# A change to a kernel

A Trainium2 kernel in raw Bass. Each change is traced through the code before it is run; then its result is given, and at the end why.

## The inputs

From the reference program:

~~~python
D_MODEL = 1024
BATCH = 1
SEQ = 512
DEPTH = 2
GRID_W = 64
CTX_LEN = 256
N_MIXERS = 2
N_GLA_LAYERS = (DEPTH + 1) // 2
N_MLA_LAYERS = DEPTH // 2
EPS = 1e-6
GLA_HEADS = 4
GLA_DK = D_MODEL // 2 // GLA_HEADS
GLA_DV = D_MODEL // GLA_HEADS
GLA_GATE_RANK = 16
GLA_GATE_NORMALIZER = 16.0
GLA_CHUNK = 64
GLA_IN = 2 * GLA_HEADS * GLA_DK + 2 * GLA_HEADS * GLA_DV
MLA_HEADS = 8
MLA_NOPE = 128
MLA_ROPE = 64
MLA_QK = MLA_NOPE + MLA_ROPE
MLA_V = 128
MLA_Q_RANK = 384
MLA_KV_RANK = 256
MLA_DOWN = MLA_Q_RANK + MLA_KV_RANK + MLA_ROPE
ROPE_THETA = 10000.0
ROPE_FREQS = MLA_ROPE // 4
Q_BLOCK = 128
D_FF = 2816
CONV_W = 3
HEAD_DIM = 64
SWA_Q_HEADS = 8
SWA_KV_HEADS = 2
WINDOW = 128
BLOCK = 128
DIFF_HEADS = 4
DIFF_QK_DIM = 64
DIFF_V_DIM = 2 * DIFF_QK_DIM
D_FF_2 = ((8 * D_MODEL // 3 + 127) // 128) * 128
CONV_WIDTH = 3
NEG = -1e30
SWA_Q = SWA_Q_HEADS * HEAD_DIM
SWA_KV = SWA_KV_HEADS * HEAD_DIM
DIFF_Q = DIFF_HEADS * 2 * DIFF_QK_DIM
DIFF_V = DIFF_HEADS * DIFF_V_DIM
def setup_inputs(seed=0):
    out = dict(first_inputs(seed))
    for name, value in second_inputs(seed + 1).items():
        if name != "x":
            out[name + "_2"] = value
    return out
def setup_inputs(seed=0):
    import zlib
    import numpy as np
    out = dict(_drawn_inputs(seed))
    spreads = {}
    factors = {'gla_gate_b': 4.126,
     'gla_out_norm': 4.358,
     'mla_q_lora_norm': 8.0,
     'mla_kv_lora_norm': 3.168,
     'mla_q_norm': 8.0,
     'mla_k_norm': 8.0,
     'ffn_conv_b': 3.029,
     'qn_a_2': 8.0,
     'kn_a_2': 8.0,
     'sink_2': 8.0,
     'qn_b_2': 5.516,
     'kn_b_2': 5.922,
     'lk2_2': 4.175,
     'subln_2': 3.916,
     'g_ffn_2': 3.25,
     'conv_b_2': 4.673}
    for name, (base, spread) in spreads.items():
        noise = np.random.default_rng([zlib.crc32(name.encode()), seed]).standard_normal(out[name].shape)
        drawn = base * np.exp(spread * noise) if base else spread * noise
        out[name] = __import__('jax').numpy.asarray(drawn.astype(out[name].dtype))
    for name, factor in factors.items():
        out[name] = (out[name] * factor).astype(out[name].dtype)
    return out
~~~

## The kernel

This version passes the check below. Parts that the changes do not touch are left out, as marked.

~~~python
from contextlib import ExitStack
import numpy as np
import concourse.bass as bass
from concourse import mybir
F32 = mybir.dt.float32
F32R = mybir.dt.float32r
I32 = mybir.dt.int32
ALU = mybir.AluOpType
ACT = mybir.ActivationFunctionType
AX = mybir.AxisListType
P = 128
D = 1024
DT = D // P
NX, NC_ = 512, 256
NT = NX + NC_
# ... lines 16 to 19 left out
FIRST_RAW = 3
# ... lines 21 to 41 left out
C_ID, C_ONE, C_BLK, C_LAM, C_SEL, C_FIX = 0, 128, 256, 384, 390, 392
# ... lines 43 to 84 left out
        self.sems, self.n, self.passed = sems, {k: 0 for k in sems}, []
    def at(self, name, lag=0, on=None):
        v = self.n[name] - lag
        return (self.sems[on or name], v) if v > 0 else None
    def next(self, name, by=1):
        self.n[name] += by
        return self.at(name)
# ... lines 92 to 190 left out
def laid_out(g):
    x = np.concatenate([g["x"][0], g["ctx"][0]], axis=0)
    return {
# ... lines 194 to 197 left out
        "c_rows": np.ascontiguousarray(np.broadcast_to(np.concatenate([g["c"].reshape(-1), g["c_ctx"].reshape(-1)]), (P, 2048))),
# ... lines 199 to 221 left out
def build(nc, A, out):
    ctx = ExitStack()
    with ctx:
# ... lines 225 to 233 left out
        X = sb("X", [P, DT, NT])
        T = sb("temps", [P, 6, NT])
        SQSUM = sb("square_sum", [P, NT])
        CF = sb("fixed_constants", [P, C_FIX])
# ... lines 238 to 242 left out
        ST = sb("row_stats", [P, 64])
# ... lines 244 to 253 left out
        SINK = v_("sinks", 0, 16)
        ROWS = [k for k, _, _ in weight_tiles()]
# ... lines 256 to 269 left out
        PS = ctx.enter_context(nc.psum_tensor("psum", [P, 8, 512], F32))
# ... lines 271 to 303 left out
        def f_(start, size):
            return AF[:, start:start + size]
        def r_(start, size):
            return AR[:, start:start + size]
        def hi_of(nt):
            return lambda k, a=0, n=None: r_(k * nt + a, n or nt)
        def lo_of(nt):
            return lambda k, a=0, n=None: r_(8 * nt + k * nt + a, n or nt)
        ADA0 = 12288
        def ada_weights(k):
            return f_(ADA0 + k * 2048, 2048)
# ... lines 315 to 319 left out
        def ada_block(b):
            if b < MIX_BLOCKS:
                return f_(MIX0 + b % 4 * 1024, 1024)
            return ADA_IN[:, :] if b % 2 else f_(C_ROWS[1] + 2048, 1024)
# ... lines 324 to 329 left out
        def raw_rows(at, c_at, shift_at, mod, gain):
            return dict(part=lambda k, lo, s: r_(at(k, lo) + (0 if s is SEG_X else c_at), seg_n(s)),
                        row=lambda k, lo: lambda a, n: r_(at(k, lo) + a, n),
                        shift=lambda k, lo: r_(at(k, lo) + shift_at, 2),
                        mod=lambda k: MOD[:, mod + 2 * k:mod + 2 * k + 2] if c_at else MOD[:, mod + 2 * k:mod + 2 * k + 1].broadcast_to([P, 2]),
# ... lines 335 to 338 left out
        def later_rows(gain):
            return dict(part=lambda k, lo, s: r_(RAW0 + 8 * lo * NX + k * NX, NX), shift=None, gain=lambda k, s: gain(k))
        def raw_of(rows, lo):
            return lambda k, a, n: rows["row"](k, lo)(a, n)
        def wide_of(lo):
            return lambda k, a=0, n=NT: r_(NORMAL(8 * lo + k) + a, n)
# ... lines 345 to 353 left out
        def raw_shift(j):
            return ST[:, 48 + 2 * j:50 + 2 * j]
# ... lines 356 to 360 left out
        def halves(ap):
            return ap.rearrange("p (a b) -> p a b", a=2)
        RS = X[:, 0:2, NX:NT]
        SCALED = [ADA_IN[:, 0:NX], ADA_IN[:, NX:2 * NX]]
        QA0, KA0, VA0, QB0, KB0, VB0, PT2, E2 = 8192, 10240, 10752, 11264, 13312, 15360, 17408, 19456
        names = """setup_dma x_in0 x_in1 x_in2 x_in3 x_in4 x_in5 x_in6 x_in7 pc_dma w_in0 w_in1 w_in2 w_in3 w_in4 w_in5 ada_in0 ada_in1 ada_in2 ada_in3 ada_in4 ada_in5 ada_in6 ada_in7 rows_in rows_silu block_in0 block_in1 block_in2 block_in3 late_in0 late_in1 out_dma w2_dma
            vt_in ready act_own dve_own w_hi w_lo lin_done free_a free_v
            tr_done cs_made ada_done ada_turned rows_made mod_made res_sq sq_added sum_done rs_made t_made h_hi h_done
# ... lines 369 to 375 stand in the diff
            if kind == 1:
                return v_("conv_w", l * 132 + tap * 44 + part * FT + half * FH + i)
            return v_("conv_w2", l * 66 + tap * FT + half * FH + i)
        def bias_col(kind, l, part, half, i):
            if kind == 1:
                return v_("conv_b", l * 44 + part * FT + half * FH + i)
            return v_("conv_b2", l * 22 + half * FH + i)
        GLA_ORDER = [[4, 5, 0, 1, 2, 3], [5, 4, 3, 2, 1, 0]]
# ... lines 384 to 415 left out
        LATENTS = ((3, NX, LC0, 384, CNQ0), (2, NT, LC0 + 3 * NX, 256, CN0), (1, NT, LC0 + 3 * NX + 2 * NT, 64, None))
        E1 = [T[:, 2 + n, :] for n in range(4)]
        KV_ROOT, KPE_ROOT, KPE_SQ = (f_(a, NT) for a in (6144, 9216, 8448))
        KV_BUFS = [X[:, 3 * t:3 * t + 3, NX:NT] for t in range(2)]
# ... lines 420 to 422 left out
        DOWN_RS = X[:, 0:3, NX:NT]
# ... lines 424 to 430 left out
        def value_rows(i):
            return f_(MV0 + i % 6 * D + i // 6 * NX, NX)
        def down_latent(m):
            return f_(LC0 + (m * NX if m < 3 else 3 * NX + (m - 3) * NT), NX if m < 3 else NT)
        def down_shift(m):
            return ST[:, 48 + 2 * m:50 + 2 * m]
        MLA_ROPES, ROPES, ROPE_LAG = 5, 13, 4
        MLA_TAILS = 20
        KPE_TURNED = f_(8448, NX)
        ROTATED = [ADA_IN[:, 0:NX], ADA_IN[:, NX:2 * NX]]
# ... lines 441 to 446 stand in the diff
            return max(0, q - 1), min(3, q + 1) - max(0, q - 1) + 1
        block = ctx.enter_context(nc.Block())
        const, weights = A["const"], A["weights"]
        NFIX = [C_FIX + i * PC for i in range(4)]
        @block.sync
        def _(sp):
            C = Counts(sems)
            def load(t):
# ... lines 455 to 460 left out
            for k in range(DT):
                sp.dma_start(X[:, k, :], xt[:, k, :]).then_inc(*C.out(f"x_in{k}", 16))
# ... lines 463 to 476 left out
            sp.dma_start(f_(C_ROWS[0], 2048), A["c_rows"]).then_inc(*C.out("rows_in", 16))
# ... lines 478 to 482 left out
            for t in range(4, N_TILES):
# ... lines 484 to 487 left out
                if t == FFN_T[0] + 3:
                    sp.dma_start(f_(C_ROWS[1], 2048), A["c_rows"]).then_inc(*C.out("rows_in", 16))
# ... lines 490 to 496 left out
            for m in range(DT):
                sp.wait_ge(*C.next("free_v"))
                sp.dma_start(out[:, m * NX:(m + 1) * NX], X[:, m, 0:NX]).then_inc(*C.out("out_dma", 16))
# ... lines 500 to 530 left out
        def _(pe):
            C = Counts(sems)
            ident, ones, blk = CF[:, C_ID:C_ID + P], CF[:, C_ONE:C_ONE + P], CF[:, C_BLK:C_BLK + P]
            mm = pe.matmul
            def linear(n, segs, hi, lo, free, slots, ready=None, between=None, upper=0, inside=None, freed=None):
# ... lines 536 to 541 left out
                n_k = ROWS[tiles[0]]
                for k in range(n_k):
# ... lines 544 to 546 left out
                    for t in tiles:
                        if inside is not None and k == 0:
                            pe.wait_ge(sems["w_lo"], t + 1)
                        for a, (w, x) in enumerate(((w_hi(t), hi), (w_hi(t), lo), (w_lo(t), hi))):
                            for s, m in pieces(segs):
                                last = mm(lin_at(t, segs, slots, upper)[:, s:s + m], w[:, c], x(k, s, m),
                                          start=(k == 0 and a == 0), stop=(k == n_k - 1 and a == 2))
                        if k == n_k - 1:
# ... lines 555 to 559 left out
            def progress(name, n):
                base = C.n[name]
                C.n[name] += n
                return lambda k: (sems[name], base + k + 1)
# ... lines 564 to 674 left out
                def at(d, t):
                    return PS[:, d, t * P:(t + 1) * P] if t < 4 else PS[:, 2, d * 256 + (t - 4) * P:d * 256 + (t - 3) * P]
# ... lines 677 to 743 left out
            def ffn(segs, raw=False):
# ... lines 745 to 751 left out
                else:
# ... lines 753 to 757 left out
                    base = C.n["up_taken"]
                    C.n["up_taken"] += FIRST_RAW
                    for n, count in enumerate((0, 1, 2, 3) if segs is ALL else (0, 0, 3, 3)):
                        freed = (sems["up_taken"], base + count) if count else ()
# ... lines 762 to 767 left out
            class Tail:
                def __init__(self):
                    self.n = 0
                def stage2(self, spec, behind):
# ... lines 772 to 781 left out
                    else:
                        for t in range(width(spec["segs"]) // P):
                            last = pe.transpose(dst[:, t * P:(t + 1) * P], T[:, par, t * P:(t + 1) * P], ident)
# ... lines 785 to 817 left out
            def lin(n, s):
# ... lines 819 to 822 left out
                if s["latent"] == "q":
                    h2, l2 = (lambda k, a, m: r_(CNQ0 + k * NX + a, m)), (lambda k, a, m: r_(CNQ0 + 1536 + k * NX + a, m))
                else:
                    h2, l2 = (lambda k, a, m: r_(CN0 + k * NT + a, m)), (lambda k, a, m: r_(CN0 + 1536 + k * NT + a, m))
# ... lines 827 to 831 left out
            def value_row(i):
# ... lines 833 to 840 left out
                for k in range(2):
                    w = slice(k * NX, (k + 1) * NX)
                    rows_hi, rows_lo = r_(a + k * NT, P), r_(a + 1536 + k * NT, P)
# ... lines 844 to 852 left out
            first = C.n["nm_made"]
            def block_of(n):
                return 2 * (n // 8) + n % 2, n // 2 % 4
            def plain(n):
                h, q = block_of(n)
                if n >= 2:
                    pe.wait_ge(sems["e_made"], n - 1)
                for a, m in ((0, NX), (NX, NC_)):
                    mm(flat(2 + n % 2)[:, a:a + m], f_(QN0 + h * NX + q * P, P), f_(MK0 + h * NT + a, m), start=True, stop=False)
# ... lines 862 to 869 left out
            def turn(n):
                pe.wait_ge(sems["p_made"], n + 1)
                if n:
                    pe.wait_ge(sems["pt_made"], n)
                for t in range(6):
                    last = pe.transpose(flat(0)[:, t * P:(t + 1) * P], E1[n % 4][:, t * P:(t + 1) * P], ident)
                last.then_inc(*C.out("tp_done"))
            def values(n):
                h, q = block_of(n)
                pe.wait_ge(sems["pt_made"], n + 1)
                if q == 0 and h >= 2:
                    pe.wait_ge(sems["y_done"], h - 1)
# ... lines 882 to 884 left out
                if q == 3:
                    last.then_inc(*C.out("pv_done"))
# ... lines 887 to 908 left out
            for name in ("nm_made", "e_made", "p_made", "pt_made"):
                C.n[name] += 32
            residual(ONLY_X, hi_of(NX), lo_of(NX), progress("y_done", 8), 2, 4)
# ... lines 912 to 916 left out
            for l in range(2):
                def sums():
                    norm_sum(ONLY_X)
                    pe.wait_ge(*C.next("lam_in"))
                    mm(PS[:, 5, 0:2], ones, ST[:, 32:34], start=True, stop=True).then_inc(*C.out("lam_sum"))
                first, t0 = C.n["free_a"], C.n["lin_done"]
                tails, turns, normed = C.n["tail_sum"], MLA_ROPES + ROPES * l, MLA_NORMS + 13 * l
                base, fed = C.n["nm_made"], C.n["y_done"]
# ... lines 925 to 929 left out
                def tail(n):
# ... lines 931 to 935 left out
                    else:
                        for t in range(4):
                            last = pe.transpose(PS[:, 0, t * P:(t + 1) * P], T[:, n % 2, t * P:(t + 1) * P], ident)
                    last.then_inc(*C.out("tail_sum"))
                def scores(n):
# ... lines 941 to 943 left out
                    lo_k, n_k = window(q)
# ... lines 945 to 947 left out
                    else:
                        pe.wait_ge(sems["nm_made"], base + n)
                    for hf in range(2):
                        last = mm(PS[:, 4 + hf, 0:n_k * P],
                                  AF[64 * hf:64 * hf + 64, QA0 + j * NX + q * P:QA0 + j * NX + (q + 1) * P],
                                  AF[64 * hf:64 * hf + 64, KA0 + lo_k * P:KA0 + (lo_k + n_k) * P], start=True, stop=True)
                    last.then_inc(*C.out("sc_done"))
                def turn(n):
                    if not 0 <= n < 16:
# ... lines 957 to 969 stand in the diff
                        return
                    j, q = n // 4, n % 4
# ... lines 972 to 980 stand in the diff
                    last.then_inc(*C.out("pv_done"))
                wide = base + 16
                def wide_scores(n):
                    j, q = n // 4, n % 4
                    if q == 0:
                        pe.wait_ge(sems["rope_made"], turns + 10 + j)
                    if n == 0:
                        pe.wait_ge(sems["nm_made"], wide)
                    elif n == 1:
                        pe.wait_ge(sems["pt_made"], wide)
                    else:
                        pe.wait_ge(sems["e_made"], wide + n - 1)
# ... lines 993 to 999 left out
                    def at(k):
                        if n == 0 and k == 3:
                            sums()
                        if p is not None:
                            if k == 0:
                                scores(p)
                            if k == 2:
                                turn(p - 1)
                            if k == 4:
                                values(p - 2)
                                scores(p + 1)
                        if n == 17 and k == 3:
                            wide_scores(0)
                        if n and k == (3 if p is None else 5):
                            tail(n - 1)
                        if n == 17 and k == 6:
                            wide_scores(1)
                        if p is not None:
                            if k == 6:
                                turn(p)
                            if k == 7:
                                values(p - 1)
# ... lines 1022 to 1025 left out
                for name in ("nm_made", "e_made", "p_made", "pt_made"):
                    C.n[name] += 16
                base = C.n["nm_made"]
                def turn(n):
                    pe.wait_ge(sems["p_made"], base + n + 1)
                    if n:
                        pe.wait_ge(sems["pt_made"], base + n)
                    else:
                        taken_from(17)
                    for t in range(4):
                        last = pe.transpose(PS[:, 0, t * P:(t + 1) * P], f_(E2 + n % 4 * 1024 + t * P, P), ident)
                    last.then_inc(*C.out("tp_done"))
                def values(n):
                    j, q = n // 4, n % 4
                    pe.wait_ge(sems["pt_made"], base + n + 1)
                    if j and (j < 3 or q == 0):
                        pe.wait_ge(*C.at("sub_rs"))
                    elif j == 0:
                        pe.wait_ge(sems["y_done"], fed + 4)
# ... lines 1045 to 1047 left out
                    if q == 3:
                        last.then_inc(*C.out("pv_done"))
                def square_sum(j):
                    pe.wait_ge(*C.next("od_made"))
# ... lines 1052 to 1069 left out
                ready = progress("y_done", 4)
# ... lines 1071 to 1073 left out
                after = C.n["lin_done"]
                def last_block(k, t):
                    if k == 0 and t == after:
                        values(15)
                    if k == 0 and t == after + 2:
                        square_sum(3)
                for name in ("nm_made", "e_made", "p_made", "pt_made"):
                    C.n[name] += 16
                residual(ONLY_X, lambda k, a, n: hi2(k + 4, a, n), lambda k, a, n: lo2(k + 4, a, n), progress("y_done", 4), 3, 4, inside=last_block)
                ffn(ONLY_X, True)
        @block.scalar
        def _(act):
            C = Counts(sems)
            eps = CF[:, C_LAM + 5:C_LAM + 6]
            def step(out_, in_, func, signal, after=None, **kw):
                wait(act, after or C.before_last())
                act.activation(out_, in_, func, **kw).then_inc(*C.out(signal))
            def load_set(which):
                act.add_instruction(mybir.InstLoadActFuncSet(name=nc.get_next_instruction_name(), act_func_set_id=which))
            def inverse_root(dst, src, dim, signal):
                step(dst, src, ACT.Ln, "act_own", scale=1.0 / dim, bias=eps)
                step(dst, dst, ACT.Exp, signal, after=C.at("act_own"), scale=-0.5)
            def split_to(last):
                while C.n["w_hi"] <= min(last, N_TILES - 1):
                    t = C.n["w_hi"]
                    act.wait_ge(sems[f"w_in{t % N_IN}"], 16 * (t // N_IN + 1))
                    step(w_hi(t), raw(t), ACT.Copy, "w_hi")
# ... lines 1101 to 1107 left out
            def norm(segs, shift, dim=D, splits=((2, 2),)):
# ... lines 1109 to 1112 left out
                for after, n in splits:
                    if after < 0:
                        split_to(t + n)
                for k in range(DT):
                    act.wait_ge(*C.next("t_made"))
                    for s in segs:
                        step(r_(k * nt + s[0], seg_n(s)), T[:, (0, 1, 3)[k % 3], s[0]:s[1]], ACT.Identity,
                             "h_hi" if s is segs[-1] else "act_own", bias=shift(k, s))
                    for after, n in splits:
                        if after == k:
# ... lines 1123 to 1137 left out
            def factor():
                load_set(LN_EXP_SET)
                act.wait_ge(*C.next("sum_done"))
                inverse_root(RS, halves(PS[:, 4, :]), D, "rs_made")
            def raw_high(m, segs, rows):
                for s in segs:
                    step(rows["part"](m, 0, s), X[:, m, s[0]:s[1]], ACT.Identity,
                         "act_own" if rows["shift"] or s is not segs[-1] else "raw_hi", scale=rows["gain"](m, s), bias=v_("zero"))
                if rows["shift"]:
                    step(rows["shift"](m, 0), rows["mod"](m), ACT.Copy, "raw_hi")
# ... lines 1148 to 1172 left out
            def ffn_up(kind, l, half, segs):
                nt = width(segs)
                for i in range(FH):
                    raw = kind == 2
                    for part in range(2):
# ... lines 1178 to 1182 left out
                        if kind == 1 or part == 0:
# ... lines 1184 to 1197 left out
                            step(T[:, part, 0:nt], src, ACT.Identity, "u_made",
                                 after=C.at("act_own") if half == 0 and 2 * i + part < FIRST_RAW and kind == 1 else None,
# ... lines 1200 to 1225 left out
            def mod_shift(l, kind):
                base = l * 96 + (0 if kind == 0 else 24) * 2
# ... lines 1228 to 1298 left out
            def squared_out():
                for t in range(NTT):
                    scrap = (SQSUM, T[:, 3])[t % 2][:, 512:768]
                    step(scrap, normed_piece(t), ACT.Square, "sq_made", after=C.at("o_taken") if t == 0 else None,
                         accum_out=ST[:, t:t + 1])
            def normed():
                step(ST[:, 8:8 + NTT], ST[:, 0:NTT], ACT.Ln, "act_own", after=C.at("sq_made"), scale=1.0 / 256, bias=eps)
                step(ST[:, 8:8 + NTT], ST[:, 8:8 + NTT], ACT.Exp, "act_own", after=C.at("act_own"), scale=-0.5)
                for t in range(NTT):
                    step(normed_piece(t), normed_piece(t), ACT.Identity, "on_made", after=C.at("act_own") if t == 0 else None,
                         scale=ST[:, 8 + t:9 + t])
# ... lines 1310 to 1342 left out
            def pipeline(specs, slots, latents):
                for n in range(len(specs) + 1):
                    latents(n)
                    if n < len(specs):
# ... lines 1347 to 1351 left out
                        else:
# ... lines 1353 to 1356 left out
                            step(T[:, 2 + par, 0:NX], src, ACT.Copy, "free_a")
# ... lines 1358 to 1368 left out
            def squares(m):
                n_t, nt, base, _, _ = LATENTS[m]
                wait(act, C.at("free_a"))
                for t in range(n_t):
                    step(KPE_SQ if m == 2 else T[:, t, 0:nt], f_(base + t * nt, nt), ACT.Square, "kpe_squared" if m == 2 else "lat_sq")
# ... lines 1374 to 1376 left out
            def latent_high(m):
                n_t, nt, _, _, dst = LATENTS[m]
                for t in range(n_t):
                    act.wait_ge(*C.next("t_made"))
                    if m:
                        step(thirds(r_(dst + t * nt, nt)), KV_BUFS[t], ACT.Copy, "h_hi")
                    else:
                        step(r_(dst + t * nt, nt), T[:, 3 if t % 2 == 0 else 5, 0:nt], ACT.Copy, "h_hi")
# ... lines 1385 to 1394 left out
            def value_row(i):
                act.wait_ge(*value_ready(i))
                step(value_rows(i), value_bank(i), ACT.Copy, "v_even")
# ... lines 1398 to 1414 left out
            SC = float(192) ** -0.5
            def exps(n):
                b = n % 2
                act.wait_ge(*C.next("nm_made"))
                step(E1[n % 4], flat(2 + b), ACT.Exp, "e_made", scale=SC,
                     bias=ST[:, 16 * b + 1:16 * b + 2], accum_out=ST[:, 16 * b + 2:16 * b + 3])
            def turned(n):
                act.wait_ge(*C.next("tp_done"))
                step(PT1[n % 4], flat(0), ACT.Copy, "pt_made")
            def outputs(h):
                act.wait_ge(*C.next("pv_done"))
                step(r_(h * NX, NX), PS[:, 2 + h % 2, :], ACT.Copy, "y_hi")
# ... lines 1427 to 1434 left out
            for p in range(18):
                for s in (2 * p, 2 * p + 1):
# ... lines 1437 to 1440 left out
                    if p > 4 and p % 4 == 1:
                        outputs(2 * (p // 4 - 1) + s % 2)
# ... lines 1443 to 1445 left out
            SC = 0.125
            for l in range(2):
# ... lines 1448 to 1452 left out
                def squared(n):
# ... lines 1454 to 1456 left out
                    step(T[:, n % 2, 0:NX], T[:, 2 + n % 2, 0:NX], ACT.Square if specs[n]["kind"] == "norm" else ACT.Copy, "free_a")
# ... lines 1458 to 1464 left out
                def exps(n):
# ... lines 1466 to 1468 left out
                    act.wait_ge(*C.next("nm_made"))
                    for hf in range(2):
                        e = f_(E2 + q * 1024 + hf * w, w)
                        step(e, e, ACT.Exp, "act_own", scale=SC, bias=ST[:, 16 * q + 4 + hf:16 * q + 5 + hf],
                             accum_out=ST[:, 16 * q + 8 + hf:16 * q + 9 + hf])
                    step(ST[:, 16 * q + 10:16 * q + 12], ST[:, 16 * q + 6:16 * q + 8], ACT.Exp, "e_made")
                def turned(n):
                    if not 0 <= n < 16:
                        return
# ... lines 1478 to 1486 stand in the diff
                    for c in range(2):
                        step(f_(E2 + q * 1024 + c * NX, NX), PS[:, 4 + 2 * (n % 2) + c, :], ACT.Exp,
                             "e_made" if c else "act_own", scale=SC, bias=ST[:, 16 * q + 4 + c:16 * q + 5 + c],
                             accum_out=ST[:, 16 * q + 8 + c:16 * q + 9 + c])
# ... lines 1491 to 1508 stand in the diff
                outputs(3)
                C.n["tail_made"] += 18
                C.n["tail_sum"] += 18
                def turned(n):
                    act.wait_ge(*C.next("tp_done"))
                    step(PTB[:, :, n % 4 * P:(n % 4 + 1) * P], PS[:, 0, :].rearrange("p (t q) -> p t q", q=P),
                         ACT.Copy, "pt_made")
                def taken(j):
                    act.wait_ge(*C.next("pv_done"))
                    if j == 3:
                        step(T[:, 1, 0:NX], PS[:, 2, :], ACT.Square, "od_made")
                    step(T[:, 0, 0:NX], PS[:, 2, :], ACT.Copy, "act_own")
                    if j < 3:
                        step(T[:, 1, 0:NX], PS[:, 2, :], ACT.Square, "od_made")
# ... lines 1523 to 1525 left out
                def outputs(j):
                    act.wait_ge(*C.next("t_made"))
                    step(r_(j * NX + 4 * NX, NX), T[:, 3, 0:NX], ACT.Copy, "y_hi")
                for n in range(16):
# ... lines 1530 to 1539 left out
                    if n > 4 and n % 4 == 3:
                        outputs(n // 4 - 1)
                taken(3)
                rooted(3)
                outputs(3)
# ... lines 1545 to 1547 left out
        def _(dve):
            C = Counts(sems)
            def step(op, signal, *args, after=None, **kw):
                wait(dve, after or C.before_last())
                op(*args, **kw).then_inc(*C.out(signal))
            tt, stt, ts, cp = dve.tensor_tensor, dve.scalar_tensor_tensor, dve.tensor_scalar, dve.tensor_copy
            def split_to(last):
                while C.n["w_lo"] <= min(last, N_TILES - 1):
                    t = C.n["w_lo"]
                    dve.wait_ge(sems["w_hi"], t + 1)
                    step(tt, "w_lo", w_lo(t), raw(t), w_hi(t).bitcast(F32), ALU.subtract)
# ... lines 1559 to 1563 left out
            def up_norm(segs, gain, shift):
# ... lines 1565 to 1568 left out
                def scaled(k):
                    for s in segs:
                        step(stt, "t_made" if s is segs[-1] else "dve_own", T[:, (0, 1, 3)[k % 3], s[0]:s[1]], X[:, k, s[0]:s[1]],
                             gain(k, s), T[:, 2, s[0]:s[1]], ALU.mult, ALU.mult)
                def taken(j):
# ... lines 1574 to 1576 left out
                    step(tt, "up_taken", halves(raw_taken_to(segs, j)), halves(src[:, 0:nt]), halves(T[:, 2, 0:nt]), ALU.mult)
                scaled(0)
                for k in range(DT):
# ... lines 1580 to 1582 left out
                    for s in segs:
                        hi, lo = [wide_of(n)(k, s[0], seg_n(s)) if segs is ALL else (hi_of, lo_of)[n](NX)(k, s[0], seg_n(s)) for n in range(2)]
                        step(stt, "h_done" if s is segs[-1] else "dve_own", lo,
                             T[:, (0, 1, 3)[k % 3], s[0]:s[1]], shift(k, s), hi.bitcast(F32), ALU.add, ALU.subtract)
# ... lines 1587 to 1594 left out
            def raw_low(m, rows, segs):
                dve.wait_ge(*C.next("raw_hi"))
                for s in segs:
                    step(stt, "dve_own" if rows["shift"] or s is not segs[-1] else "raw_done", rows["part"](m, 1, s), X[:, m, s[0]:s[1]],
                         rows["gain"](m, s), rows["part"](m, 0, s).bitcast(F32), ALU.mult, ALU.subtract)
                if rows["shift"]:
                    step(tt, "raw_done", rows["shift"](m, 1), rows["mod"](m), rows["shift"](m, 0).bitcast(F32), ALU.subtract)
            def add_square(m, nt):
# ... lines 1603 to 1605 left out
                step(tt, "sq_added", SQSUM[:, 0:nt], SQSUM[:, 0:nt], T[:, 4 + m % 2, 0:nt], ALU.add, after=C.at("sq_added"))
            def modulation(b):
# ... lines 1608 to 1611 left out
                for s in (1, 0) if rows < 64 else (0,):
                    dst = ada_block(b) if s == 0 else scratch.rearrange("p a n -> p (a n)")[:, 0:1024]
                    step(dve.tensor_tensor_reduce, "dve_own" if s else "mod_made", dst, ada_block(b), f_(C_ROWS[late] + s * 1024, 1024),
# ... lines 1615 to 1619 left out
            def residual(segs, gate, squares, upper=0, rows=None):
                nt = width(segs)
                for m in range(8):
# ... lines 1623 to 1630 left out
                    for s in segs:
                        x = X[:, m, s[0]:s[1]]
                        step(stt, "free_v" if s is segs[-1] else "dve_own", x, lin_at(t, segs, 4, upper)[:, s[0]:s[1]], gate(m, s), x,
# ... lines 1634 to 1645 left out
            def conv(kind, l, half, i, part, segs, src):
                marks = []
                for s in segs:
                    n = seg_n(s)
                    u, b = T[:, part, s[0]:s[1]], src[:, s[0]:s[1]]
                    step(stt, "dve_own", u[:, 1:n], b[:, 0:n - 1], conv_col(kind, l, 0, part, half, i), u[:, 1:n], ALU.mult, ALU.add)
                    marks.append(C.at("dve_own"))
                for s, mark in zip(segs, marks):
                    n = seg_n(s)
                    u, b = T[:, part, s[0]:s[1]], src[:, s[0]:s[1]]
                    step(stt, "free_v" if s is segs[-1] else "dve_own", u[:, 0:n - 1], b[:, 1:n],
                         conv_col(kind, l, 2, part, half, i), u[:, 0:n - 1], ALU.mult, ALU.add, after=mark)
            def ffn_up(kind, l, half, segs):
                nt = width(segs)
                for i in range(FH):
                    raw = kind == 2
                    for part in range(2):
# ... lines 1663 to 1668 left out
                        if raw and part == 0:
                            dve.wait_ge(*C.at("lin_done"))
                            src = SCALED[i % 2]
                            step(tt, "raw_scaled", halves(src), halves(lin_at(t, segs, 4)), RS, ALU.mult)
# ... lines 1673 to 1682 left out
                    if raw:
                        step(tt, "prod_made", halves(T[:, 3, 0:NX]), halves(T[:, 3, 0:NX]), RS, ALU.mult, after=C.at("free_v"))
# ... lines 1685 to 1785 left out
                step(tt, "dve_own", tile_decay(h), chunk[:, :, 0::2], chunk[:, :, 1::2], ALU.mult)
# ... lines 1787 to 1815 left out
            def masked(h, fill):
# ... lines 1817 to 1829 left out
                halves = [T[:, d, :].rearrange("p (a n) -> p a n", a=2) for d in range(2)]
# ... lines 1831 to 1845 left out
            def gated(h):
# ... lines 1847 to 1850 left out
                for v in range(2):
                    if h + 1 < GH:
                        step(tt, "gated", GATED[v], GATED[v], f_(r_tile(h, v), NT), ALU.mult)
                    else:
                        step(stt, "gated", GATED[v], turned(h, v), v_("gla_norm", v), f_(r_tile(h, v), NT), ALU.mult, ALU.mult)
            def low(h, v):
                dve.wait_ge(*C.next("h_hi"))
                step(tt, "h_done", r_(r_tile(h, v), NT), GATED[v], r_(y_tile(h, v), NT).bitcast(F32), ALU.subtract)
# ... lines 1859 to 1868 left out
            for h in range(GH):
# ... lines 1870 to 1886 left out
                else:
                    gated(h - 1)
                    for v in range(2):
                        low(h - 1, v)
            gated(GH - 1)
            for v in range(2):
                low(GH - 1, v)
            residual(ALL, mod_col(0, 16), True, 1, UP_ROWS[ALL])
            ffn(1, 0, ALL, mod_gain(0, 1), mod_col(0, 24), mod_col(0, 40), next_gain=DOWN_ROWS)
            def rotate(dst, key=False):
# ... lines 1897 to 1899 left out
                step(tt, "dve_own", f_(dst, NX), f_(dst, NX), CP[:, PC_COS:PC_COS + NX], ALU.mult)
                step(tt, "rope_made", f_(dst, NX), f_(dst, NX), SQSUM[:, 0:NX], ALU.add, after=C.at("dve_own"))
            def pipeline(specs, latents):
                def tail(n):
# ... lines 1904 to 1907 left out
                    step(stt, "tail_made", f_(s_["dst"], nt), key_buffer(n) if n >= FIRST_KEY else T[:, 2 + n % 2, 0:nt], v_(s_["gain"]),
                         T[:, 4 + n % 2, 0:nt], ALU.mult, ALU.mult)
                for n in range(len(specs) + 1):
                    latents(n)
                    if FIRST_KEY <= n <= LAST_KEY:
# ... lines 1913 to 1915 left out
                        step(cp, "key_taken", key_buffer(n), lin_at(t, ALL, 2), after=C.at("rope_made") if n == FIRST_KEY + 2 else None)
# ... lines 1917 to 1927 left out
            def taken(m):
# ... lines 1929 to 1933 left out
                step(tt, "down_taken" if m < 3 else "dve_own", halves(to[:, 0:NX]), halves(src[:, 0:NX]), DOWN_RS[:, 0:2], ALU.mult)
                if m >= 3:
                    step(tt, "down_taken", to[:, NX:NT], src[:, NX + 2:WIDE], DOWN_RS[:, 2], ALU.mult)
            def latent_sum(m):
                nt, n_t = NX if m == 0 else NT, 3 - m
                dve.wait_ge(*C.next("lat_sq", n_t))
                for t in range(1, n_t):
                    step(tt, "lat_sum" if t == n_t - 1 else "dve_own", SQSUM[:, 0:nt],
                         T[:, 0, 0:nt] if t == 1 else SQSUM[:, 0:nt], T[:, t, 0:nt], ALU.add, after=None if t == 1 else C.at("dve_own"))
            def latent(m):
                n_t, nt, base, _, dst = LATENTS[m]
                dve.wait_ge(*C.next("rs_made"))
                for t in range(n_t):
                    buf = T[:, 3 if t % 2 == 0 else 5, 0:nt]
                    step(stt, "t_made", buf, f_(base + t * nt, nt), v_("q_lora", t), T[:, 4, 0:nt], ALU.mult, ALU.mult)
                    dve.wait_ge(*C.next("h_hi"))
                    a = dst + t * nt
                    step(tt, "cn_done", r_(a + 1536, nt), buf, r_(a, nt).bitcast(F32), ALU.subtract)
            def latents(n):
                _, nt, base, _, dst = LATENTS[1]
                if n == 0:
                    dve.wait_ge(*C.next("rs_made"))
                    for t in range(2):
                        step(stt, "t_made", KV_BUFS[t], thirds(f_(base + t * nt, nt)), v_("kv_lora", t), thirds(KV_ROOT), ALU.mult, ALU.mult)
                if n == 1:
                    dve.wait_ge(*C.next("rs_made"))
                    step(stt, "kpe_made", f_(KPE0, nt), f_(LATENTS[2][2], nt), v_("kn_rope"), KPE_ROOT, ALU.mult, ALU.mult)
                if n == 2:
                    for t in range(2):
                        dve.wait_ge(*C.next("h_hi"))
                        a = dst + t * nt
                        step(tt, "cn_done", thirds(r_(a + 1536, nt)), KV_BUFS[t], thirds(r_(a, nt).bitcast(F32)), ALU.subtract)
# ... lines 1966 to 1984 left out
            SC = float(192) ** -0.5
            def negated_max(n):
# ... lines 1987 to 1989 left out
                step(dve.reduce_max, "dve_own", ST[:, 16 * b:16 * b + 1], flat(2 + b), AX.X)
                step(ts, "nm_made", ST[:, 16 * b + 1:16 * b + 2], ST[:, 16 * b:16 * b + 1], -SC, None, ALU.mult, after=C.at("dve_own"))
            def probs(n):
                b = n % 2
                dve.wait_ge(*C.next("e_made"))
                step(dve.reciprocal, "dve_own", ST[:, 16 * b + 3:16 * b + 4], ST[:, 16 * b + 2:16 * b + 3])
                step(ts, "p_made", E1[n % 4], E1[n % 4], ST[:, 16 * b + 3:16 * b + 4], None, ALU.mult, after=C.at("dve_own"))
            def low(h):
                dve.wait_ge(*C.next("y_hi"))
                step(tt, "y_done", r_(8 * NX + h * NX, NX), PS[:, 2 + h % 2, :], r_(h * NX, NX).bitcast(F32), ALU.subtract)
# ... lines 2000 to 2010 left out
            for p in range(1, 18):
# ... lines 2012 to 2015 left out
                if ended is not None:
                    low(ended)
                if p < 16:
                    probs(2 * p)
                    probs(2 * p + 1)
                if ended is not None:
                    low(ended + 1)
            residual(ONLY_X, mod_col(1, 16), True, 4, UP_ROWS[ONLY_X])
            ffn(1, 1, ONLY_X, mod_gain(1, 1), mod_col(1, 24), mod_col(1, 40), next_gain=later_rows(lambda m: v_("g_attn", m)))
# ... lines 2025 to 2030 stand in the diff
                t0 = ahead()
                dve.wait_ge(*C.next("rs_made"))
                dve.wait_ge(*C.next("lam_exp"))
                step(tt, "dve_own", LAM[:, 2:3], LAM[:, 1:2], LAM[:, 0:1], ALU.subtract)
                step(tt, "dve_own", LAM[:, 3:4], LAM[:, 2:3], CF[:, C_LAM + l:C_LAM + l + 1], ALU.add, after=C.at("dve_own"))
                step(tt, "dve_own", LAM[:, 4:5], v_("subln", l), CF[:, C_LAM + 2 + l:C_LAM + 3 + l], ALU.mult)
                SC = 0.125
                def stats(n):
                    q = n % 4
                    lo_k, w = window(q)
                    w *= P
# ... lines 2042 to 2066 stand in the diff
                    step(tt, "raw_scaled", halves(T[:, 2 + n % 2, 0:NX]), halves(lin_at(t0 + n, ONLY_X, 2, t0)), RS, ALU.mult,
                         after=C.at("tail_made") if n >= 2 else None)
                def tail(n):
                    s_ = specs[n]
                    if s_["kind"] == "norm":
                        dve.wait_ge(*C.next("tail_rs"))
                        step(stt, "tail_made", f_(s_["dst"], NX), T[:, 2 + n % 2, 0:NX], v_(s_["gain"], l), T[:, 4 + n % 2, 0:NX],
                             ALU.mult, ALU.mult)
                    else:
# ... lines 2076 to 2078 left out
                def wide_maxima(n):
                    b, s = n % 2, 16 * (n % 4)
                    dve.wait_ge(*C.next("sc_done"))
                    step(dve.reduce_max, "dve_own", ST[:, s:s + 2], PS[:, 4 + 2 * b:6 + 2 * b, :], AX.X)
                    step(ts, "nm_made", ST[:, s + 4:s + 6], ST[:, s:s + 2], -SC, None, ALU.mult, after=C.at("dve_own"))
                def wide_probs(n):
                    s = 16 * (n % 4)
                    e = [f_(E2 + n % 4 * 1024 + c * NX, NX) for c in range(2)]
                    dve.wait_ge(*C.next("e_made"))
                    step(dve.reciprocal, "dve_own", ST[:, s + 12:s + 14], ST[:, s + 8:s + 10])
                    known = C.at("dve_own")
                    step(ts, "dve_own", e[0], e[0], ST[:, s + 12:s + 13], None, ALU.mult, after=known)
                    step(tt, "dve_own", ST[:, s + 14:s + 15], ST[:, s + 13:s + 14], LAM[:, 3:4], ALU.mult)
                    step(stt, "p_made", e[0], e[1], ST[:, s + 14:s + 15], e[0], ALU.mult, ALU.add, after=C.at("dve_own"))
                for n in range(1, 19):
                    p = band_step(n)
                    if n == 18:
                        wide_maxima(1)
                    scaled(n - 1)
                    if n == 18:
                        wide_probs(0)
                    if p:
                        probs(p - 1)
# ... lines 2102 to 2108 stand in the diff
                        tail(n - 2)
                    if n >= 4 and specs[n - 4].get("rope") is not None:
                        rotate(specs[n - 4]["rope"])
                    if n < BAND:
                        ahead()
                    if p is not None and p < 16:
                        probs(p)
                    if n == 17:
                        wide_maxima(0)
                    if n >= BAND and specs[n - 1]["kind"] != "norm":
                        tail(n - 1)
# ... lines 2120 to 2125 stand in the diff
                    step(stt, "t_made", T[:, 3, 0:NX], T[:, 0, 0:NX], LAM[:, 4:5], T[:, 2, 0:NX], ALU.mult, ALU.mult, after=C.at("y_done"))
                def low(j):
                    dve.wait_ge(*C.next("y_hi"))
                    step(tt, "y_done", r_(j * NX + 12 * NX, NX), T[:, 3, 0:NX], r_(j * NX + 4 * NX, NX).bitcast(F32), ALU.subtract)
                for n in range(16):
                    if n:
                        wide_probs(n)
                    if n + 2 < 16:
                        wide_maxima(n + 2)
                    if n % 2 == 0:
                        t = ahead()
                    else:
                        dve.wait_ge(*C.at("lin_done"))
                        x = X[:, n // 2, 0:NX]
# ... lines 2140 to 2142 left out
                    if n > 4 and n % 4 == 0:
                        low(n // 4 - 2)
                low(2)
                split_to(C.n["lin_done"] + 2)
                scaled_out()
                low(3)
# ... lines 2149 to 2167 left out
~~~

## The check

Each version is built for the chip and then run in the instruction-level simulator with its race detector on. The run must end, and the outputs must be finite and agree with the reference within bounds. A version can fail by a data race, a semaphore race, a deadlock, NaN or inf, wrong values, a read of memory that it has not written, or a refusal by the build. The simulator fills memory that was never written with NaN and refuses most reads of bytes that still belong to an earlier tile. The race detector takes semaphore waits and drains, with what follows from them, as order. Queue order serves between TensorE's matmuls and transposes, except in the row-tile case below; on another engine it does not order a compute instruction's write after an earlier compute instruction's read, whatever the distance. It also counts as data races, when nothing orders them, two engines on one PSUM bank and 32-partition quadrant, reads included; two matmuls from different row tiles of one tiling mode into one bank and quadrant; and two Pool instructions in which different Q7 cores both read or both write the same 16 partitions, the cores being counted from each operand's start partition. A wait on an engine's compute instruction covers its earlier compute instructions. Most reads of SBUF or PSUM bytes last written under another tensor's name are refused, padding included.

## Change 1, to the kernel above

~~~diff
--- before.py
+++ after.py
@@ -369,7 +369,7 @@
             vt_done z_shared z_done z_taken l_made b_made exps_made ends_made ks_made lk_made qk_made q2_made kt_done kt_made sc_done mt_made
             state_done upd o_done o_taken sq_made on_made ot_done ot_taken gated u_made silu_made prod_made act_hi act_ready
             tail_sum tail_rs tail_made rot_in0 rot_in1 kpe_in rope_made down_taken key_taken v_done v_even v_odd up_taken lat_sq lat_sum kpe_squared cn_done kpe_made
-            nm_made e_made p_made tp_done pt_made pv_done y_hi y_done od_made
+            nm_made e_made p_made tp_done pt_made pv_done factor_made y_scaled y_hi y_done od_made
             lam_in lam_sum lam_exp sub_rs zero_made raw_hi raw_done raw_scaled dve_gate""".split()
         sems = {n: ctx.enter_context(nc.semaphore(n)) for n in names}
         def conv_col(kind, l, tap, part, half, i):
@@ -441,6 +441,11 @@
         PT1 = [AF[:, PT0 + i * NT:PT0 + (i + 1) * NT] for i in range(4)]
         PTB = AF[:, PT2:PT2 + 2048].rearrange("p (t q) -> p t q", q=NX)
         BAND = 9
+        SCALED_AFTER = 12
+        NORMED = X[:, 2:4, NX:NT]
+        FACTOR = [f_(E2 + q * 1024 + NX, NX) for q in (0, 3)]
+        def one_over_sums(q):
+            return f_(E2 + (1 + q // 2) * 1024 + 6 * P + q % 2 * P, P)
         def band_step(n):
             return 2 * (n - BAND) if BAND <= n < 18 else None
         def window(q):
@@ -957,13 +962,18 @@
                         return
                     q = n % 4
                     lo_k, n_k = window(q)
-                    pe.wait_ge(sems["p_made"], base + n + 1)
+                    pe.wait_ge(sems["e_made" if n < SCALED_AFTER else "p_made"], base + n + 1)
                     if n:
                         pe.wait_ge(sems["pt_made"], base + n)
                     for hf in range(2):
                         for t in range(n_k):
                             a = E2 + q * 1024 + hf * n_k * P + t * P
                             last = pe.transpose(PS[:, 6 + hf, t * P:(t + 1) * P], f_(a, P), ident)
+                    if 1 <= n <= SCALED_AFTER:
+                        pe.wait_ge(sems["p_made"], base + n)
+                        if n >= 2:
+                            pe.wait_ge(sems["factor_made"], SCALED_AFTER * l + n - 1)
+                        last = pe.transpose(PS[:, 6, 3 * P:4 * P], one_over_sums((n - 1) % 4), ident)
                     last.then_inc(*C.out("tp_done"))
                 def values(n):
                     if not 0 <= n < 16:
@@ -972,9 +982,9 @@
                     lo_k, n_k = window(q)
                     pe.wait_ge(sems["pt_made"], base + n + 1)
                     if q == 0 and j:
-                        pe.wait_ge(sems["y_done"], fed + j)
-                    for hf in range(2):
-                        for t in range(n_k):
+                        pe.wait_ge(sems["y_scaled"], 3 * l + j)
+                    for t in range(n_k):
+                        for hf in range(2):
                             a = PT2 + (q % 2) * 1024 + hf * n_k * P + t * P
                             last = mm(PS[64 * hf:64 * hf + 64, 2, q * P:(q + 1) * P],
                                       f_(VA0 + (lo_k + t) * P + 64 * hf, 64), f_(a, P), start=(t == 0), stop=(t == n_k - 1))
@@ -1478,9 +1488,21 @@
                     w = window(n % 4)[1] * P
                     act.wait_ge(*C.next("tp_done"))
                     step(f_(PT2 + n % 2 * 1024, 2 * w).rearrange("p (h k) -> p h k", h=2), PS[:, 6:8, 0:w], ACT.Copy, "pt_made")
+                C.n["pv_done"] += SCALED_AFTER
+                def factor_copied(n):
+                    j, q = n // 4, n % 4
+                    if not 0 <= n < SCALED_AFTER:
+                        return
+                    if q == 0 and j >= 2:
+                        act.wait_ge(sems["y_scaled"], 3 * l + j - 1)
+                    step(FACTOR[j % 2][:, q * P:(q + 1) * P], PS[:, 6, 3 * P:4 * P], ACT.Copy, "factor_made")
                 def outputs(j):
-                    act.wait_ge(*C.next("pv_done", 4))
-                    step(r_(j * NX, NX), PS[:, 2, :], ACT.Copy, "y_hi")
+                    if j < 3:
+                        act.wait_ge(*C.next("y_scaled"))
+                        step(halves(r_(j * NX, NX)), NORMED, ACT.Copy, "y_hi")
+                    else:
+                        act.wait_ge(*C.next("pv_done", 4))
+                        step(r_(j * NX, NX), PS[:, 2, :], ACT.Copy, "y_hi")
                 def wide_exps(n):
                     q = n % 4
                     act.wait_ge(*C.next("nm_made"))
@@ -1491,18 +1513,20 @@
                 for n in range(1, 18):
                     squared(n - 1)
                     p = band_step(n)
-                    if p is not None and p >= 6 and p % 4 == 2:
-                        outputs((p - 6) // 4)
                     if p is None:
                         tail_root(n - 1)
                     ahead()
                     if p is not None:
                         turned(p - 1)
                         exps(p)
+                        factor_copied(p - 2)
                         tail_root(n - 1)
                     if p is not None:
                         turned(p)
                         exps(p + 1)
+                        factor_copied(p - 1)
+                    if p is not None and p >= 6 and p % 4 == 2:
+                        outputs((p - 6) // 4)
                 wide_exps(0)
                 squared(17)
                 wide_exps(1)
@@ -2025,6 +2049,8 @@
             specs = second_specs(QA0, KA0, VA0, QB0, KB0, VB0)
             one = lambda m, s: G1S[:, 0:1]
             dve.wait_ge(*C.next("pc_dma", 16))
+            C.n["pv_done"] = 8
+            step(ts, "dve_own", SINK, SINK, -1.0, None, ALU.mult)
             for l in range(2):
                 for c in range(2):
                     step(tt, "lam_in" if c else "dve_own", ST[:, 32 + c:33 + c], v_(f"lq{c + 1}", l), v_(f"lk{c + 1}", l), ALU.mult)
@@ -2042,25 +2068,33 @@
                     return f_(E2 + q * 1024, 2 * w).rearrange("p (h k) -> p h k", h=2), 16 * q, w, PC_MASK + (lo_k - q + 1) * P
                 def maxima(n):
                     e, s, w, m = stats(n)
-                    sink = SINK[:, l * 8 + 2 * (n // 4):l * 8 + 2 * (n // 4) + 2]
+                    neg_sink = SINK[:, l * 8 + 2 * (n // 4):l * 8 + 2 * (n // 4) + 2]
                     dve.wait_ge(*C.next("sc_done"))
                     step(tt, "dve_own", e, PS[:, 4:6, 0:w],
                          CP[:, m:m + w].rearrange("p (h k) -> p h k", h=1).broadcast_to([P, 2, w]), ALU.add)
                     step(dve.reduce_max, "dve_own", ST[:, s:s + 2], e, AX.X, after=C.at("dve_own"))
-                    step(stt, "dve_own", ST[:, s + 2:s + 4], ST[:, s:s + 2], SC, sink, ALU.mult, ALU.max, after=C.at("dve_own"))
-                    known = C.at("dve_own")
-                    step(ts, "dve_own", ST[:, s + 4:s + 6], ST[:, s + 2:s + 4], -1.0, None, ALU.mult, after=known)
-                    step(tt, "nm_made", ST[:, s + 6:s + 8], sink, ST[:, s + 2:s + 4], ALU.subtract)
+                    step(stt, "dve_own", ST[:, s + 4:s + 6], ST[:, s:s + 2], -SC, neg_sink, ALU.mult, ALU.min,
+                         after=C.at("dve_own"))
+                    step(tt, "nm_made", ST[:, s + 6:s + 8], ST[:, s + 4:s + 6], neg_sink, ALU.subtract, after=C.at("dve_own"))
                 def probs(n):
                     e, s, w, _ = stats(n)
                     dve.wait_ge(*C.next("e_made"))
                     step(tt, "dve_own", ST[:, s + 12:s + 14], ST[:, s + 8:s + 10], ST[:, s + 10:s + 12], ALU.add)
+                    if n < SCALED_AFTER:
+                        step(dve.reciprocal, "p_made", one_over_sums(n % 4).rearrange("p (h o) -> p h o", h=2),
+                             ST[:, s + 12:s + 14].rearrange("p (h o) -> p h o", o=1).broadcast_to([P, 2, 64]), after=C.at("dve_own"))
+                        return
                     step(dve.reciprocal, "dve_own", ST[:, s + 12:s + 14], ST[:, s + 12:s + 14], after=C.at("dve_own"))
                     step(tt, "p_made", e, e, ST[:, s + 12:s + 14].rearrange("p (h o) -> p h o", o=1).broadcast_to([P, 2, w]), ALU.mult,
                          after=C.at("dve_own"))
+                def values_scaled(j):
+                    dve.wait_ge(*C.next("factor_made", 4))
+                    dve.wait_ge(*C.next("pv_done", 4))
+                    step(tt, "y_scaled", NORMED, halves(PS[:, 2, :]), halves(FACTOR[j % 2]), ALU.mult)
                 def low(j):
                     dve.wait_ge(*C.next("y_hi"))
-                    step(tt, "y_done", r_(j * NX + 8 * NX, NX), PS[:, 2, :], r_(j * NX, NX).bitcast(F32), ALU.subtract)
+                    step(tt, "y_done", halves(r_(j * NX + 8 * NX, NX)), NORMED if j < 3 else halves(PS[:, 2, :]),
+                         halves(r_(j * NX, NX).bitcast(F32)), ALU.subtract)
                 tails, normed = C.n["tail_sum"], C.n["tail_rs"]
                 def scaled(n):
                     dve.wait_ge(sems["lin_done"], t0 + n + 1)
@@ -2102,7 +2136,9 @@
                     if p is not None and p < 16:
                         maxima(p)
                     if p is not None and p >= 6 and p % 4 == 2:
-                        low((p - 6) // 4)
+                        values_scaled((p - 6) // 4)
+                    if p is not None and p >= 8 and p % 4 == 0:
+                        low((p - 8) // 4)
                     if n < 18 and p is not None:
                         ahead()
                     if n >= 2 and (specs[n - 2]["kind"] == "norm" or n < BAND + 1):
@@ -2120,6 +2156,7 @@
                     if p is not None and p + 1 < 16:
                         maxima(p + 1)
                 low(3)
+                C.n["pv_done"] += 8
                 C.n["tail_sum"] += 18
                 def scaled_out():
                     dve.wait_ge(*C.next("sub_rs"))
~~~

### Trace

1. Hunks in order.
- Semaphores `factor_made`, `y_scaled` added.
- `SCALED_AFTER = 12`; `NORMED = X[:, 2:4, NX:NT]`; `FACTOR` at E2+512 and E2+3584, 512 wide; `one_over_sums(q)` at E2+1792, 1920, 2816, 2944, 128 wide.
- PE `turn`: waits `e_made` for n<12; extra transpose into `PS[:, 6, 384:512]` for n=1..12.
- PE `values`: waits `y_scaled` for `y_done`; loops swapped, t outside hf.
- ACT: `C.n["pv_done"] += 12`; `factor_copied` reads bank 6; `outputs` reads `NORMED` for j<3.
- ACT loop: `factor_copied` calls; `outputs` moved to the end of the trip.
- DVE: `C.n["pv_done"] = 8`; `SINK` negated in place.
- DVE `maxima` rewritten, `probs` writes `one_over_sums`, new `values_scaled`, `low` reads `NORMED`.
- DVE loop: `values_scaled` at p=6,10,14; `low` at p=8,12,16; `pv_done += 8`.

2. Layout in E2. Windows have n_k = 2,3,3,2, so slot q holds e in its first 512, 768, 768, 512 words. `FACTOR` takes 512..1023 of slots 0 and 3; `one_over_sums` takes 768..1023 of slots 1 and 2. No overlap with e. Bank 6 transposes reach column 383 at most, so 384:512 is free. `NORMED` is X tiles 2,3, apart from `RS` in tiles 0,1. The wide phase overwrites all of E2: `wide_exps(0)` comes after `outputs(2)` on ACT, which waits for `values_scaled(2)`, the last `FACTOR` reader, and slot 1 of `wide_exps(1)` follows `tp_done` of turn 12 and later. Those writes are ordered.

3. `pv_done` counts. MLA gives 8 (one per head at q==3). Each layer gives 16 band plus 4 wide. DVE waits 12,16,20 in layer 0, adds 8 to reach 28, then 32,36,40: these are values(3), (7), (11) of each layer. ACT adds 12, then 4 in `outputs(3)`: 8+16=24, as before. Counts agree.

4. `factor_made`. ACT trips p=0..16 call `factor_copied(p-2)`, `(p-1)`, live for 0..11: 12 per layer. `factor_copied(p-2)` follows `turned(p-1)`, whose `tp_done` covers the transpose of `one_over_sums` for block p-2. PE turn(n) waits `12l+n-1`, the copy of block n-2, the previous reader of columns 384:512. DVE waits 4, 8, 12. Matching.

5. Bank 6 between PE and ACT. ACT trip p=2 issues `turned(1)`, `exps(2)`, `factor_copied(0)`. `factor_copied(0)` reads `PS[:, 6, 384:512]` on all quadrants. PE `turn(2)` writes `PS[:, 6, t*P:...]` first, behind two waits: `e_made >= base+3` (exps(2)) and `pt_made >= base+2` (turned(1)). Both signals come from ACT instructions issued before `factor_copied(0)`. The `factor_made` wait sits after the hf/t transposes, in front of the extra one only. Question: does an earlier PE wait cover the copy? PE order in trip p=2: `scores(2)` k=0, `turn(1)` k=2, `values(0)`, `scores(3)` k=4, `tail(n-1)` k=5, `turn(2)` k=6.
- `scores(3)` waits `nm_made >= base+3`, DVE `maxima(2)`, which in DVE trip p=2 follows `probs(1)` (`e_made` of exps(1), ACT trip p=0) and `scaled`. No path to the copy.
- `values(0)` waits `pt_made` of turned(0).
- `tail(n-1)`: its waits are left out. Its printed operand is `T[:, n % 2]`, written by `squared(n-1)` at the head of the same ACT trip, before `turned(p-1)`. `tail_root(n-1)` follows `factor_copied(p-2)` on ACT and is downstream of the tail, not upstream.
No printed wait orders `factor_copied(0)` before the first transposes of `turn(2)`.

6. The odd turns give the same pattern. ACT issues `turned(2)`, `exps(3)`, `factor_copied(1)`; `turn(3)` at k=2 of PE trip p=4 waits for exps(3) and turned(2). In front of it `scores(4)` waits `nm_made >= base+4`, `maxima(3)`, which precedes exps(3). The waits inside `linear` are left out; `lin` slots are read by `scaled` on DVE, and `scaled(n-1)` in DVE trip p=4 needs only `lin_done`. The next ACT signal after the copy, `squared` of the following trip, feeds the tail at k=5, later than k=2. So PE is released by exps(3) finishing, the same moment ACT begins `factor_copied(1)` on bank 6. The Trainium skill, "PSUM — Partial Sum Buffer", states that two engines on one bank and quadrant collide even at disjoint columns, and the check counts this as a data race. It recurs for turns 2..11; turn(12) waits `p_made` of probs(12) after exps(12), which also does not cover `factor_copied(10)`.

7. Deadlock. turn(n)'s extra transpose needs probs(n-1) and the copy of n-2. turn(2) needs probs(1), in DVE trip p=2 right after `scaled`, and `factor_copied(0)`, which needs turn(1) and on ACT also stands behind exps(2), for which turn(2) waits anyway. `values_scaled(0)` at DVE p=6 needs `factor_copied(3)` (ACT p=4, after turn(4) and exps(5), whose `maxima(5)` ends DVE trip p=4) and values(3) at PE p=4, k=7. `values(4)` at PE p=6, k=4 waits `y_scaled >= 1`; DVE reaches it after `maxima(6)`, whose `scores(6)` is at k=0. ACT `outputs(0)` at the end of p=6 then passes. `factor_copied(8)` waits `y_scaled >= 3l+1`, long met. No cycle forms.

8. `NORMED` and `FACTOR` reuse. `values_scaled(1)` (p=10) overwrites `NORMED` after `low(0)` (p=8), which waited `y_hi`, covering the ACT read. The DVE read in `low(0)` is followed by DVE ops signalling `p_made`, `nm_made` with `after=C.at("dve_own")` waits, which cover earlier DVE instructions. `FACTOR[0]` for j=2 is guarded by the `y_scaled` wait; j=0 and j=1 of the layer come after long chains.

9. Bank 2. `values(4j)` waits `y_scaled >= 3l+j`, the only reader now for j<3. For j=3, ACT then DVE read in turn through `y_hi`, and wide `values` waits `y_done >= fed+4`. Interleaved groups: hf=0 writes partitions 0..63, hf=1 64..127, different quadrants, so `start=True` on one leaves the other's bits. The last matmul is t=n_k-1, hf=1.

10. Arithmetic. min(-SC·max, -sink) = -max(SC·max, sink) in s+4; s+6 = -m - (-sink) = sink - m. Transposing [query, h·64+o] gives [h·64+o, query], matching the bank 2 layout. `values_scaled` has one PSUM input. Unnormalised exps are at most 1. `SINK` is negated once, after `pc_dma`; `C.before_last()` is left out, and many waited DVE ops lie before its first read. `turn` reading e after `e_made` is sound, since the third ACT step covers both Exp steps.

11. Weighing. Counts, layout and values hold, and no cycle appears. The unordered pair of steps 5 and 6, ACT reading bank 6 in `factor_copied(n-2)` while PE's first transposes of `turn(n)` write bank 6, has no order on any schedule according to the printed lines, and is met from turn(2) or turn(3) of layer 0. The forecast is a data race by PSUM bank conflict.

Verdict before the run: it fails with a data race (chance of passing: 7 in 100).

### Result

The version failed with a data race.

~~~text
PsumBankConflict: PSUM bank conflict (core 0): PE WRITE(psum) and the earlier Activation READ(psum) both use PSUM bank 6, partitions 0-31, and nothing orders them: the earlier instruction is Activation instruction #947 and engine PE is only synchronized with Activation instructions through #946.
Prior Instruction I-18601 : ACT Activation wait:S[act_own]>=146 out=[dt.float32@arena_set+19968:[[32768, 128], [1, 128]]] in=[dt.float32@psum_set+3456:[[4096, 128], [1, 128]], 0, 1, 0] func=ActivationFunctionType.Copy  update:S[factor_made]++1
Current Instruction I-10315 :  PE Matmult wait:S[pt_made]>=34 out=[dt.float32@psum_set+3072:[[4096, 128], [1, 128]]] in=[dt.float32@fixed_constants_set:[[392, 128], [1, 128]], dt.float32@arena_set+21504:[[32768, 128], [1, 128]]] start_tensor_calc=True stop_tensor_calc=True is_transpose=True tile_size=(128, 128) tile_position=(0, 0) 
~~~

## Trying a fix

Steps 5 and 6 found this fault: the message's Activation read #947 is `factor_copied`, and PE is synchronized only through #946. The `factor_made` wait must precede the first transposes of `turn`; it must also cover `turn(13)`, which has no such wait after `factor_copied(11)`.

~~~diff
--- before.py
+++ after.py
@@ -964,4 +964,6 @@
                     lo_k, n_k = window(q)
                     pe.wait_ge(sems["e_made" if n < SCALED_AFTER else "p_made"], base + n + 1)
+                    if 2 <= n <= SCALED_AFTER + 1:
+                        pe.wait_ge(sems["factor_made"], SCALED_AFTER * l + n - 1)
                     if n:
                         pe.wait_ge(sems["pt_made"], base + n)
@@ -972,6 +974,4 @@
                     if 1 <= n <= SCALED_AFTER:
                         pe.wait_ge(sems["p_made"], base + n)
-                        if n >= 2:
-                            pe.wait_ge(sems["factor_made"], SCALED_AFTER * l + n - 1)
                         last = pe.transpose(PS[:, 6, 3 * P:4 * P], one_over_sums((n - 1) % 4), ident)
                     last.then_inc(*C.out("tp_done"))
~~~

`turn(n)` now waits for the copy of block n-2 before it touches bank 6, and `turn(13)` waits for count 12 of its layer. That copy needs only `turn(n-1)` and, for block 8, a `y_scaled` count reached earlier, so no cycle forms. ACT issues it before `outputs`. `wide_scores(1)` is covered through `turned(15)`. The remaining risk is a second fault in left-out lines, such as reuse of `NORMED` or how `step` orders the negated sinks. Chance of passing: 84 in 100.

The patched version passed the check.

The run confirms the moved `factor_made` wait and its reach to `turn(13)` together, not each alone; nothing ran on a chip. The patch cures the fault, and gives up the overlap of a block's first transposes with the copy of block n-2. The forecast's "That copy needs only `turn(n-1)`" is false: on ACT the copy also stands behind `exps(n)`, which waits for `nm_made`; `turn(n)` already waits for that `exps(n)`. No further printed place needs mending.

## Why change 1 failed

The Trainium skill, "PSUM — Partial Sum Buffer", gives the deciding rule: two engines on one bank and quadrant collide, even at disjoint columns. Before the change `turned` was bank 6's only printed ACT reader in the band phase, and `pt_made` covered it. On a chip an overlap would raise `PSUM_COLLISION` and can give the reader wrong data (not run).

The trace in hindsight. The forecast was right. Step 5 decided it, naming the reported pair. One clause of step 6 is false: `scaled(n-1)` does not need only `lin_done`, since its printed step also waits `after=C.at("tail_made") if n >= 2 else None`. That count comes from `tail` calls of earlier DVE trips, and the reported pair does not rest on it. The message settles step 5's doubt about the left-out waits of `tail(n-1)`, and step 11's "turn(2) or turn(3)" as turn(2). Step 6 rested on the left-out waits in `linear`, and its list stopped at turn(12); `turn(13)` against `factor_copied(11)` went unnamed, which the patched version's `SCALED_AFTER + 1` covers. Step 10 rested on the left-out `C.before_last()`; the patched version keeps those lines and passes.

To carry over. When a change uses spare columns of a PSUM bank for a new reader on another engine, check that something orders that reader before the first later TensorE write to the same bank and quadrant, not only before the write to the same columns. Check the trip after the last one as well.
